# A change to a kernel

A Trainium2 kernel in Tile for eight cores. Each change is traced through the code before it is run; then its result is given, and at the end why.

## The inputs

From the reference program:

~~~python
D_MODEL = 2048
BATCH = 1
SEQ = 256
DEPTH = 1
N_BRANCH = 4
BRANCH_W = D_MODEL // 4
FOX_HEADS = 8
FOX_HD = BRANCH_W // FOX_HEADS
Q_BLOCK = 128
CONV_W = BRANCH_W
CONV_K = 31
GLA_HEADS = 4
GLA_DK = BRANCH_W // 2
GLA_DV = BRANCH_W
GLA_HK = GLA_DK // GLA_HEADS
GLA_HV = GLA_DV // GLA_HEADS
GLA_RANK = 16
GLA_TEMP = 16.0
GLA_CHUNK = 16
POOL_GROUPS = 4
POOL_GW = BRANCH_W // POOL_GROUPS
POOL_WINDOWS = (2, 4, 8, 16)
D_FF = 5632
FFN_K = 3
EPS = 1e-6
IN_SIZES = (BRANCH_W, BRANCH_W, BRANCH_W, FOX_HEADS,
            2 * CONV_W,
            GLA_DK, GLA_DK, GLA_DV, GLA_RANK, GLA_DV,
            BRANCH_W,
            N_BRANCH * D_MODEL)
D_IN = sum(IN_SIZES)
kernel_name = "hybrid_fox_conformer_gla_pool_block"
_first_inputs = setup_float32
_narrow_inputs = setup_float32
~~~

The reference program's inputs, by name, type and shape, before any split over the cores:

~~~text
x: bfloat16 [1, 256, 2048]
norm1_g: bfloat16 [1, 2048]
w_in: bfloat16 [1, 2048, 12824]
fox_fb: bfloat16 [1, 8]
fox_qg: bfloat16 [1, 64]
fox_kg: bfloat16 [1, 64]
conv_dw: bfloat16 [1, 31, 512]
conv_db: bfloat16 [1, 512]
conv_ln_g: bfloat16 [1, 512]
conv_ln_b: bfloat16 [1, 512]
gla_wa: bfloat16 [1, 16, 256]
gla_ba: bfloat16 [1, 256]
gla_og: bfloat16 [1, 512]
pool_w: bfloat16 [1, 4, 128, 128]
pool_scale: bfloat16 [1, 512]
gate_b: bfloat16 [1, 8192]
w_branch: bfloat16 [1, 4, 512, 2048]
w_out: bfloat16 [1, 2048, 2048]
norm2_g: bfloat16 [1, 2048]
ffn_up: bfloat16 [1, 2048, 11264]
ffn_dw: bfloat16 [1, 3, 11264]
ffn_db: bfloat16 [1, 11264]
ffn_down: bfloat16 [1, 5632, 2048]
~~~

## The kernel

This version passes the check below.

~~~python
import numpy as np
import ml_dtypes
import concourse.bass as bass
from concourse import mybir
ALL = ("core_a", "core_b", "hbm")
PAIR = ("core_a", "core_b")
ACTF = mybir.ActivationFunctionType
ALU = mybir.AluOpType
AX = mybir.AxisListType
BF = mybir.dt.bfloat16
F32 = mybir.dt.float32
EPS = 1e-6
R8 = [list(range(8))]
def input_shard_spec():
    return {
        "fox_fb": (None, ALL),
        "conv_dw": (None, None, ALL),
        "conv_db": (None, ALL),
        "gla_wa": (None, None, PAIR),
        "gla_ba": (None, PAIR),
        "gla_og": (None, ALL),
        "w_branch": (None, None, None, ALL),
        "w_out": (None, None, ALL),
        "norm2_g": (None, ALL),
        "ffn_down": (None, None, ALL),
    }
def _consts():
    bf = ml_dtypes.bfloat16
    i = np.arange(128)
    ident = np.eye(128)
    ident2 = (i[:, None] % 64 == np.arange(64)[None, :]).astype(np.float64)
    blk = (i[:, None] // 64 == i[None, :] // 64).astype(np.float64)
    cmask = np.where(i[None, :] <= i[:, None], 0.0, -1e30)
    masks = np.zeros((128, 8, 128))
    for lv in range(1, 8):
        b = 2**lv
        h = b // 2
        masks[:, lv - 1, :] = (
            (i[:, None] // b == i[None, :] // b) & (i[:, None] % b < h) & (i[None, :] % b >= h)
        )
    masks[:, 7, :] = np.eye(128)
    c = np.concatenate([ident, blk, cmask, ident2, masks.reshape(128, 1024)], axis=1).astype(bf)
    pm = np.zeros((4, 128, 3, 128))
    for g, w in enumerate((2, 4, 8, 16)):
        m = np.zeros((256, 256))
        for t in range(256):
            lo = max(t + 1 - w, 0)
            m[lo : t + 1, t] = 1.0 / (t + 1 - lo)
            m[t, t] -= 1.0
        pm[g, :, 0] = m[:128, :128]
        pm[g, :, 1] = m[:128, 128:]
        pm[g, :, 2] = m[128:, 128:]
    return c, pm.reshape(4, 128, 384).astype(bf)
def kernel(tc, ins, outs):
    nc = tc.nc
    V, A, P, T = nc.vector, nc.scalar, nc.gpsimd, nc.tensor
    cst, pmat = _consts()
    cst_d = nc.inline_tensor(cst, name="cst_tab")
    pm_d = nc.inline_tensor(pmat, name="pool_tab")
    win = ins["w_in"]
    x = ins["x"]
    out = outs[0]
    sp = nc.sync.partition_id()
    gp = nc.gpsimd.partition_id()
    with (
        tc.sbuf_pool(name="keep", bufs=1) as kp,
        tc.sbuf_pool(name="ring", bufs=8) as ring,
        tc.sbuf_pool(name="work", bufs=2) as wk,
        tc.psum_pool(name="pmm", bufs=4) as pmm,
        tc.psum_pool(name="psm", bufs=4) as psm,
    ):
        def mm(shape=(128, 512), dt=F32):
            return pmm.tile(list(shape), dt, tag="mm", name="mmt")
        def sm(shape=(128, 512), dt=F32):
            return psm.tile(list(shape), dt, tag="sm", name="smt")
        def chunk(cols=256):
            return ring.tile([128, 16, cols], BF, tag="w", name="wchunk")
        def keep(shape, dt, name, tag=None):
            return kp.tile(list(shape), dt, name=name, tag=tag or name)
        def wt(shape, dt, name, bufs=6):
            kb = int(np.prod(shape[1:])) * (4 if dt == F32 else 2)
            kb = max(64, kb)
            return wk.tile(list(shape), dt, name=name, tag=f"w{kb}", bufs=bufs)
        cs = keep([128, 1472], BF, "cs")
        ident, blk, cmask, ident2 = cs[:, 0:128], cs[:, 128:256], cs[:, 256:384], cs[:, 384:448]
        masks = cs[:, 448:1472]
        xt = keep([128, 2, 2048], BF, "xt", "t8")
        for h in range(2):
            nc.sync.dma_start(out=xt[:, h, :], in_=x[0, h * 128 : (h + 1) * 128, :])
        A.dma_start(out=cs[:, 0:448], in_=cst_d[:, 0:448])
        rowsA = keep([16, 128], BF, "rowsA")
        A.dma_start(out=rowsA[:], in_=ins["norm1_g"][0].rearrange("(k c) -> k c", c=128))
        epsc = keep([128, 1], F32, "epsc")
        V.memset(epsc[:], EPS)
        A.preload_act_table_set("natural_log_exp_and_others")
        ones_bf = keep([128, 128], BF, "ones_bf")
        V.memset(ones_bf[:], 1.0)
        lnones = keep([128, 128], BF, "lnones")
        V.memset(lnones[:], 1.0 / 512.0)
        ones_f = keep([128, 256], F32, "ones_f")
        V.memset(ones_f[:], 1.0)
        u2 = keep([128, 288], BF, "u2")
        V.memset(u2[:, 0:32], 0.0)
        V.memset(u2[:, 284:288], 0.0)
        inflight = []
        pace = [5.5]
        def wdma(dst, src, cost):
            d = nc.sync.dma_start(out=dst, in_=src)
            tot, dep = cost, None
            for prev, pc in reversed(inflight):
                tot += pc
                if tot > pace[0]:
                    dep = prev
                    break
            if dep is not None:
                tc.add_manual_dep(
                    d.ins, dep.ins.name,
                    mybir.DependencyInfo(mybir.DependencyClass.Sync, mybir.DependencyReason.DATA),
                    reason="pace weight loads",
                )
            inflight.append((d, cost))
        def kpc(src):
            return src.rearrange("(k p) c -> p k c", p=128)
        def wcols(dst, c0, n):
            wdma(dst, kpc(win[0, :, bass.ds(c0, n)]), max(0.9, n * (0.0228 if n < 256 else 0.0123)))
        def whalves(dst, src, n):
            for kh in range(2):
                wdma(dst[:, kh * 8 : kh * 8 + 8, :], kpc(src(kh * 1024)), n * 0.00615)
        C1 = chunk()
        pr = sp // 2
        wcols(C1[:, :, 192:208], 3592, 16)
        wcols(C1[:, :, 224:225], sp + 1536, 1)
        wcols(C1[:, :, 128:192], sp * 64 + 3608, 64)
        wcols(C1[:, :, 0:64], pr * 64 + 2568, 64)
        wcols(C1[:, :, 64:128], pr * 64 + 2824, 64)
        V.memset(C1[:, :, 208:224], 0.0)
        C0 = chunk()
        C2 = keep([128, 16, 256], BF, "C2", "t12")
        wcols(C0[:, :, 192:256], sp * 64 + 2056, 64)
        wcols(C0[:, :, 128:192], sp * 64 + 1544, 64)
        wcols(C2[:, :, 0:64], sp * 64 + 3080, 64)
        wcols(C2[:, :, 64:128], pr * 256 - sp * 64 + 3144, 64)
        wcols(C0[:, :, 0:64], sp * 64, 64)
        wcols(C0[:, :, 64:128], sp * 64 + 512, 64)
        wdma(cs[:, 448:1472], cst_d[:, 448:1472], 0.8)
        wcols(C2[:, :, 128:192], sp * 64 + 1024, 64)
        wcols(C2[:, :, 192:256], sp * 64 + 4120, 64)
        Wg = [chunk() for _ in range(4)]
        for n in range(4):
            whalves(Wg[n], lambda k, n=n: win[0, k : k + 1024, bass.ds(sp * 256 + (4632 + n * 2048), 256)], 256)
        wb = chunk()
        wbv = ins["w_branch"][0].rearrange("n (k p) c -> p (n k) c", p=128)
        for kh in range(2):
            wdma(wb[:, kh * 8 : kh * 8 + 8, :], wbv[:, kh * 8 : kh * 8 + 8, :], 1.57)
        wo = chunk()
        whalves(wo, lambda k: ins["w_out"][0, k : k + 1024, :], 256)
        up = ins["ffn_up"]
        pace[0] = 5.0
        WU = []
        for s in range(2):
            w = chunk()
            whalves(w, lambda k, s=s: up[0, k : k + 1024, bass.ds(sp * 704 + s * 5632, 256)], 256)
            WU.append(w)
        for kh in range(2):
            for s in range(2):
                w = ring.tile([128, 8, 384], BF, tag="w", name="wchunk")
                wdma(w[:], kpc(up[0, kh * 1024 : kh * 1024 + 1024, bass.ds(sp * 704 + (256 + s * 5632), 384)]), 2.36)
                WU.append(w)
        wl = keep([128, 16, 128], BF, "wl", "t12")
        for s in range(2):
            wdma(wl[:, :, s * 64 : s * 64 + 64], kpc(up[0, :, bass.ds(sp * 704 + (640 + s * 5632), 64)]), 1.46)
        dnw = ins["ffn_down"][0].rearrange("(r k) c -> k r c", r=8)
        WD = []
        for c in range(3):
            w = chunk()
            for s in range(2):
                i = c * 2 + s
                n = 128 if i < 5 else 64
                wdma(w[0:n, s * 8 : s * 8 + 8, :], dnw[i * 128 : i * 128 + n], 1.6)
            WD.append(w)
        rowsB = keep([32, 128], BF, "rowsB")
        V.memset(rowsB[:], 0.0)
        rowsC = keep([8, 16, 128], BF, "rowsC", "t4c")
        P.memset(rowsC[:], 0.0)
        wa2 = keep([16, 128], BF, "wa2")
        P.dma_start(out=wa2[:, 0:64], in_=ins["gla_wa"][0])
        P.dma_start(out=wa2[:, 64:128], in_=ins["gla_wa"][0])
        P.dma_start(out=rowsB[20:21, 0:64], in_=ins["gla_ba"][:, :])
        P.dma_start(out=rowsB[20:21, 64:128], in_=ins["gla_ba"][:, :])
        P.dma_start(out=rowsB[0:15, :], in_=ins["conv_dw"][0, 0:30, :].rearrange("(j two) c -> j (two c)", two=2))
        P.dma_start(out=rowsB[15:16, 0:64], in_=ins["conv_dw"][0, 30:31, :])
        P.dma_start(out=rowsB[16:17, 0:64], in_=ins["conv_db"][:, :])
        P.dma_start(out=rowsB[17:18, 0:64], in_=ins["gla_og"][:, :])
        P.dma_start(out=rowsC[0:4, 15, :], in_=ins["pool_scale"][0].rearrange("(k c) -> k c", c=128))
        A.dma_start(out=rowsB[19:20, 0:64], in_=ins["fox_qg"][:, :])
        A.dma_start(out=rowsB[19:20, 64:128], in_=ins["fox_kg"][:, :])
        A.dma_start(out=rowsB[21:22, 96:97], in_=ins["fox_fb"][:, :])
        pw = keep([128, 4, 128], BF, "pw")
        P.dma_start(out=pw[:], in_=ins["pool_w"][0].rearrange("g p c -> p g c"))
        pm = keep([128, 3, 128], BF, "pm")
        P.dma_start(
            out=pm[:], in_=pm_d[bass.ds(gp // 2, 1), :, :].rearrange("o p (b c) -> (o p) b c", b=3)
        )
        xown = keep([128, 2, 256], BF, "xown")
        P.dma_start(out=xown[:], in_=x[0, :, bass.ds(gp * 256, 256)].rearrange("(h p) c -> p h c", p=128))
        P.dma_start(
            out=rowsC[0:2, 8:12, :],
            in_=ins["gate_b"][0].rearrange("(n d) -> n d", n=4)[:, bass.ds(gp * 256, 256)].rearrange(
                "n (k c) -> k n c", c=128
            ),
        )
        P.dma_start(out=rowsC[0:4, 12, :], in_=ins["conv_ln_g"][0].rearrange("(k c) -> k c", c=128))
        P.dma_start(out=rowsC[0:4, 13, :], in_=ins["conv_ln_b"][0].rearrange("(k c) -> k c", c=128))
        P.dma_start(out=rowsC[0:2, 14, :], in_=ins["norm2_g"][0].rearrange("(k c) -> k c", c=128))
        for s in range(2):
            P.dma_start(
                out=rowsC[0:5, 3 * s : 3 * s + 3, :],
                in_=ins["ffn_dw"][0, :, bass.ds(gp * 704 + s * 5632, 640)].rearrange("k (i c) -> i k c", c=128),
            )
            P.dma_start(
                out=rowsC[5:6, 0:3, s * 64 : s * 64 + 64],
                in_=ins["ffn_dw"][0:1, :, bass.ds(gp * 704 + (640 + s * 5632), 64)],
            )
            P.dma_start(
                out=rowsC[0:5, 6 + s, :],
                in_=ins["ffn_db"][0, bass.ds(gp * 704 + s * 5632, 640)].rearrange("(k c) -> k c", c=128),
            )
            P.dma_start(
                out=rowsC[5:6, 6, s * 64 : s * 64 + 64], in_=ins["ffn_db"][0:1, bass.ds(gp * 704 + (640 + s * 5632), 64)]
            )
        G = {}
        for nm in ("conv", "fox", "pool", "gla"):
            G[nm] = keep([128, 8, 256], BF, "G" + nm)
        Gy = [keep([128, 8, 256], BF, f"Gy{h}") for h in range(2)]
        Gx = [keep([128, 8, 258], BF, f"Gx{h}") for h in range(2)]
        Gg = [[keep([128, 8, 256], BF, f"Gg{i}") for i in range(3)], [G["conv"], G["fox"], G["pool"]]]
        Gf = Gy
        shared = [G[nm][:] for nm in G] + [g[:] for g in Gy + Gx + Gg[0]]
        with (
            tc.collective(replica_groups=R8, shared_outs=shared, sems=16) as cc,
            tc.manual_schedule(engines={mybir.EngineType.PE, mybir.EngineType.Activation, mybir.EngineType.DVE}),
        ):
            nsem = [0]
            def gather(dst, src):
                s = cc.sems[nsem[0]]
                nsem[0] += 1
                inc = cc.remote_dma_broadcast_einops(dst, src, remote_sem=s, repeat="R p f -> S p R f")
                cc.wait_inc(s, 16, acquire=[dst])
            wps = sm((128, 128))
            def warm(n):
                for _ in range(n):
                    T.matmul(wps[:], lhsT=ones_bf[:], rhs=ones_bf[:], start=True, stop=True)
            warm(44)
            ss1 = keep([128, 4], F32, "ss1")
            rs1 = keep([128, 2], F32, "rs1")
            g1 = keep([128, 16], F32, "g1")
            xn = [keep([128, 2048], BF, "junk", "t4a"), keep([128, 2048], BF, "junk2", "t4b")]
            groups = [(0, 4, V), (4, 7, A), (7, 10, V), (10, 13, A), (13, 16, V)]
            tps = {}
            for n, (k0, k1, eng) in enumerate(groups):
                t = (mm if n < 4 else sm)((128, 4, 256), BF)
                for kt in range(k0, k1):
                    tps[kt] = (t[:, kt - k0, :], eng)
            for h in range(2):
                j = xn[h]
                A.activation(out=j[:, 0:1024], in_=xt[:, h, 0:1024], func=ACTF.Square, accum_out=ss1[:, 2 * h : 2 * h + 1])
                V.scalar_tensor_tensor(
                    out=j[:, 1024:2048], in0=xt[:, h, 1024:2048], scalar=1.0, in1=xt[:, h, 1024:2048],
                    op0=ALU.mult, op1=ALU.mult, accum_out=ss1[:, 2 * h + 1 : 2 * h + 2],
                )
                V.tensor_tensor(
                    out=rs1[:, h : h + 1], in0=ss1[:, 2 * h : 2 * h + 1], in1=ss1[:, 2 * h + 1 : 2 * h + 2], op=ALU.add
                )
                A.activation(out=rs1[:, h : h + 1], in_=rs1[:, h : h + 1], func=ACTF.Ln, scale=1.0 / 2048, bias=epsc[:])
                A.activation(out=rs1[:, h : h + 1], in_=rs1[:, h : h + 1], func=ACTF.Exp, scale=-0.5)
                if h == 0:
                    tgA = sm((128, 16), BF)
                    T.transpose(tgA[:, 0:16], rowsA[:], ident[0:16, 0:16])
                    V.tensor_copy(g1[:], tgA[:, 0:16])
                for q in range(2):
                    V.tensor_scalar(
                        out=j[:, q * 1024 : q * 1024 + 1024], in0=xt[:, h, q * 1024 : q * 1024 + 1024],
                        scalar1=rs1[:, h : h + 1], scalar2=None, op0=ALU.mult,
                    )
                for kt in range(16):
                    T.transpose(
                        tps[kt][0][:, h * 128 : (h + 1) * 128], xn[h][:, kt * 128 : (kt + 1) * 128], ident
                    )
                if h == 0:
                    warm(30)
            hT = keep([128, 16, 256], BF, "hT")
            for kt in range(16):
                src, eng = tps[kt]
                if eng is V:
                    V.tensor_scalar(out=hT[:, kt, :], in0=src, scalar1=g1[:, kt : kt + 1], scalar2=None, op0=ALU.mult)
                else:
                    A.activation(out=hT[:, kt, :], in_=src, func=ACTF.Copy, scale=g1[:, kt : kt + 1])
            def proj(dst, w, c0, n):
                for kt in range(16):
                    T.matmul(dst, lhsT=w[:, kt, c0 : c0 + n], rhs=hT[:, kt, :], start=kt == 0, stop=kt == 15)
            prm = keep([128, 32], F32, "prm")
            prb = keep([128, 16], BF, "prb")
            prc = keep([128, 16, 8], F32, "prc")
            def col(i, a=0, b=128):
                return prm[a:b, i : i + 1]
            def colc(s, i, a=0, b=128):
                return prc[a:b, s, i : i + 1]
            z4 = mm((128, 256))
            proj(z4[0:97, :], C1, 128, 97)
            gaT = wt([16, 256], BF, "gaT")
            A.activation(out=gaT[:], in_=z4[64:80, :], func=ACTF.Copy)
            tgB = sm((128, 32), BF)
            T.transpose(tgB[:, 0:32], rowsB[:], ident[0:32, 0:32])
            V.tensor_copy(prm[:], tgB[:, 0:32])
            V.tensor_copy(prb[:], tgB[:, 0:16])
            xg = sm((128, 256))
            T.matmul(xg[:], lhsT=wa2[:], rhs=gaT[:], start=True, stop=True)
            z2 = mm((128, 256))
            proj(z2[:], C1, 0, 128)
            dwd = keep([128, 16, 64], BF, "dwd")
            P.tensor_tensor(
                out=dwd[:],
                in0=ident2.unsqueeze(1).broadcast_to([128, 16, 64]),
                in1=prb[:].unsqueeze(2).broadcast_to([128, 16, 64]),
                op=ALU.mult,
            )
            def logsig(dst, src, bias, m):
                A.activation(out=dst, in_=src, func=ACTF.Abs, bias=bias)
                A.activation(out=dst, in_=dst, func=ACTF.Exp, scale=-1.0)
                A.activation(out=dst, in_=dst, func=ACTF.Ln, bias=1.0)
                if bias is None or isinstance(bias, float):
                    V.tensor_scalar(out=m, in0=src, scalar1=0.0, scalar2=None, op0=ALU.min)
                else:
                    V.tensor_scalar(out=m, in0=src, scalar1=bias, scalar2=0.0, op0=ALU.add, op1=ALU.min)
                V.tensor_tensor(out=dst, in0=m, in1=dst, op=ALU.subtract)
            gx = wt([128, 256], F32, "gx")
            gmin = wt([128, 256], F32, "gmin")
            logsig(gx[:], xg[:], col(20), gmin[:])
            Bc = keep([128, 256], F32, "Bc")
            V.tensor_tensor_scan(Bc[:], ones_f[:], gx[:], 0.0, op0=ALU.mult, op1=ALU.add)
            qq = keep([128, 256], BF, "qq")
            kk = keep([128, 256], BF, "kk")
            for hf in range(2):
                A.activation(out=qq[hf * 64 : hf * 64 + 64, :], in_=z2[0:64, :], func=ACTF.Copy, scale=0.125)
                A.activation(out=kk[hf * 64 : hf * 64 + 64, :], in_=z2[64:128, :], func=ACTF.Copy)
            Dl = keep([128, 4, 256], F32, "Dl", "t4a")
            for lv in range(8, 0, -1):
                hf, j = (lv - 1) // 4, (lv - 1) % 4
                b = 2**lv
                h = b // 2
                ps = slice(hf * 64, hf * 64 + 64)
                v3 = Bc[ps, :].rearrange("p (n b) -> p n b", b=b)
                d3 = Dl[ps, j, :].rearrange("p (n b) -> p n b", b=b)
                rf = v3[:, :, h - 1 : h].broadcast_to([64, 256 // b, h])
                V.tensor_tensor(out=d3[:, :, 0:h], in0=rf, in1=v3[:, :, 0:h], op=ALU.subtract)
                V.tensor_tensor(out=d3[:, :, h:b], in0=v3[:, :, h:b], in1=rf, op=ALU.subtract)
            z1 = mm((128, 256))
            proj(z1[:], C0, 128, 128)
            ce = wt([64, 256], F32, "ce")
            cmin = wt([64, 256], F32, "cmin")
            logsig(ce[:], z1[64:128, :], 0.0, cmin[:])
            A.activation(out=ce[:], in_=ce[:], func=ACTF.Exp)
            V.tensor_tensor(out=u2[0:64, 30:286], in0=z1[0:64, :], in1=ce[:], op=ALU.mult)
            V.tensor_copy(u2[64:128, 29:285], u2[0:64, 30:286])
            vt = [keep([128, 256], BF, f"vt{h}") for h in range(2)]
            def vproj(c0, c1):
                for h in range(2):
                    zt = mm((128, 128))
                    for kt in range(16):
                        T.matmul(
                            zt[:, 0 : c1 - c0], lhsT=hT[:, kt, h * 128 : (h + 1) * 128], rhs=C2[:, kt, c0:c1],
                            start=kt == 0, stop=kt == 15,
                        )
                    A.activation(out=vt[h][:, c0:c1], in_=zt[:, 0 : c1 - c0], func=ACTF.Copy)
            vproj(0, 128)
            E3 = keep([128, 3, 4, 256], BF, "E3", "t8")
            Ee, QE, KE = E3[:, 0], E3[:, 1], E3[:, 2]
            A.activation(out=Ee, in_=Dl[:], func=ACTF.Exp, scale=1.0 / 16)
            V.tensor_tensor(out=QE, in0=Ee, in1=qq[:].unsqueeze(1).broadcast_to([128, 4, 256]), op=ALU.mult)
            V.tensor_tensor(out=KE, in0=Ee, in1=kk[:].unsqueeze(1).broadcast_to([128, 4, 256]), op=ALU.mult)
            lz = keep([97, 256], F32, "lz")
            zmin = wt([128, 256], F32, "zmin")
            logsig(lz[:], z4[0:97, :], col(21, 0, 97), zmin[0:97, :])
            cv = sm((64, 256))
            for j in range(16):
                T.matmul(cv[:], lhsT=dwd[:, j, :], rhs=u2[:, 2 * j : 2 * j + 256], start=j == 0, stop=j == 15)
            mconv = keep([64, 256], BF, "mconv")
            A.activation(out=mconv[:], in_=cv[:], func=ACTF.Identity, bias=col(16, 0, 64))
            gather(G["conv"][0:64], mconv[:])
            ats = []
            for tb in range(2):
                tsl = slice(tb * 128, tb * 128 + 128)
                at = wt([128, 8, 128], BF, "at", bufs=2)
                for hf in range(2):
                    ap_ = sm((128, 4, 128))
                    ps = slice(hf * 64, hf * 64 + 64)
                    for j in range(4):
                        if hf == 1 and j == 3:
                            T.matmul(ap_[:, j, :], lhsT=kk[ps, tsl], rhs=qq[ps, tsl], start=True, stop=True)
                        else:
                            T.matmul(ap_[:, j, :], lhsT=KE[ps, j, tsl], rhs=QE[ps, j, tsl], start=True, stop=True)
                    V.tensor_tensor(
                        out=at[:, hf * 4 : hf * 4 + 4, :],
                        in0=ap_[:],
                        in1=masks[:, hf * 512 : hf * 512 + 512].rearrange("p (l t) -> p l t", l=4),
                        op=ALU.mult,
                    )
                ats.append(at)
            ax = sm((128, 128))
            T.matmul(ax[:], lhsT=KE[64:128, 3, 0:128], rhs=QE[64:128, 3, 128:256], start=True, stop=True)
            atx = wt([128, 128], BF, "atx")
            A.activation(out=atx[:], in_=ax[:], func=ACTF.Copy)
            z0 = mm((128, 256))
            proj(z0[:], C0, 0, 128)
            sq0 = wt([128, 256], BF, "sq0")
            A.activation(out=sq0[:], in_=z0[:], func=ACTF.Square)
            sr = keep([64, 256], F32, "sr")
            A.activation(out=sr[:], in_=lz[0:64, :], func=ACTF.Exp)
            V.tensor_tensor(out=sr[:], in0=z4[0:64, :], in1=sr[:], op=ALU.mult)
            nfc = keep([1, 256], F32, "nfc")
            V.tensor_tensor_scan(nfc[:], ones_f[0:1, :], lz[96:97, :], 0.0, op0=ALU.mult, op1=ALU.subtract)
            sps = sm((128, 256))
            T.matmul(sps[:], lhsT=blk, rhs=sq0[:], start=True, stop=True)
            frs = wt([128, 256], F32, "frs")
            A.activation(out=frs[:], in_=sps[:], func=ACTF.Ln, scale=1.0 / 64, bias=epsc[:])
            A.activation(out=frs[:], in_=frs[:], func=ACTF.Exp, scale=-0.5)
            qg8 = keep([64, 1], F32, "qg8")
            V.tensor_scalar(out=qg8[:], in0=col(19, 0, 64), scalar1=0.125, scalar2=None, op0=ALU.mult)
            qn = keep([64, 256], BF, "qn")
            kn = keep([64, 256], BF, "kn")
            V.scalar_tensor_tensor(out=qn[:], in0=z0[0:64, :], scalar=qg8[:], in1=frs[0:64, :], op0=ALU.mult, op1=ALU.mult)
            V.scalar_tensor_tensor(
                out=kn[:], in0=z0[64:128, :], scalar=col(19, 64, 128), in1=frs[64:128, :], op0=ALU.mult, op1=ALU.mult
            )
            oT = sm((128, 256))
            for tb in range(2):
                tsl = slice(tb * 128, tb * 128 + 128)
                for lv in range(8):
                    T.matmul(
                        oT[:, tsl], lhsT=vt[tb][:, 0:128], rhs=ats[tb][:, lv, :], start=lv == 0,
                        stop=(lv == 7 and tb == 0),
                    )
            T.matmul(oT[:, 128:256], lhsT=vt[0][:, 0:128], rhs=atx[:], start=False, stop=True)
            sqo = wt([128, 256], BF, "sqo")
            A.activation(out=sqo[:], in_=oT[:], func=ACTF.Square)
            vproj(128, 256)
            sso = sm((64, 256))
            T.matmul(sso[:], lhsT=ones_bf[:, 0:64], rhs=sqo[:], start=True, stop=True)
            gr = wt([64, 256], F32, "gr")
            A.activation(out=gr[:], in_=sso[:], func=ACTF.Ln, scale=1.0 / 128, bias=epsc[0:64])
            A.activation(out=gr[:], in_=gr[:], func=ACTF.Exp, scale=-0.5)
            V.tensor_tensor(out=gr[:], in0=gr[:], in1=sr[:], op=ALU.mult)
            mgla = keep([64, 256], BF, "mgla")
            V.scalar_tensor_tensor(
                out=mgla[:], in0=oT[0:64, :], scalar=col(17, 0, 64), in1=gr[:], op0=ALU.mult, op1=ALU.mult
            )
            gather(G["gla"][0:64], mgla[:])
            pts = []
            for tb in range(2):
                n = (tb + 1) * 128
                sc = sm((128, 256))
                T.matmul(sc[:, :n], lhsT=qn[:, tb * 128 : (tb + 1) * 128], rhs=kn[:, :n], start=True, stop=False)
                T.matmul(sc[:, :n], lhsT=ones_f[0:1, 0:128], rhs=nfc[0:1, :n], start=False, stop=False)
                T.matmul(sc[:, tb * 128 : n], lhsT=ident, rhs=cmask, start=False, stop=True)
                nmx = wt([128, 1], F32, "nmx")
                V.tensor_reduce(out=nmx[:], in_=sc[:, :n], axis=AX.X, op=ALU.max, negate=True)
                pr_t = wt([128, 256], BF, "pr_t")
                sume = wt([128, 1], F32, "sume")
                A.activation(out=pr_t[:, :n], in_=sc[:, :n], func=ACTF.Exp, bias=nmx[:], accum_out=sume[:])
                pts.append((pr_t, sume))
            for tb in range(2):
                n = (tb + 1) * 128
                pr_t, sume = pts[tb]
                V.reciprocal(sume[:], sume[:])
                V.tensor_scalar(out=pr_t[:, :n], in0=pr_t[:, :n], scalar1=sume[:], scalar2=None, op0=ALU.mult)
            mx = sm((64, 256))
            T.matmul(mx[:, 0:128], lhsT=vt[0][:, 192:256], rhs=pm[:, 0, :], start=True, stop=True)
            T.matmul(mx[:, 128:256], lhsT=vt[0][:, 192:256], rhs=pm[:, 1, :], start=True, stop=False)
            T.matmul(mx[:, 128:256], lhsT=vt[1][:, 192:256], rhs=pm[:, 2, :], start=False, stop=True)
            mpool = keep([64, 256], BF, "mpool")
            A.activation(out=mpool[:], in_=mx[:], func=ACTF.Copy)
            gather(G["pool"][0:64], mpool[:])
            gs = keep([128, 2, 8, 128], BF, "gs", "t4b")
            tgC = sm((128, 16, 8), BF)
            for s in range(16):
                T.transpose(tgC[:, s, :], rowsC[:, s, :], ident[0:8, 0:8])
            V.tensor_copy(prc[:], tgC[:])
            hb = keep([128, 4, 8], F32, "hb")
            V.tensor_scalar(out=hb[:], in0=prc[:, 8:12, :], scalar1=0.5, scalar2=None, op0=ALU.mult)
            g2h = keep([128, 8], F32, "g2h")
            V.tensor_scalar(out=g2h[:], in0=prc[:, 14, :], scalar1=0.5, scalar2=None, op0=ALU.mult)
            ident_2 = keep([128, 128], BF, "ident_2")
            V.tensor_scalar(out=ident_2[:], in0=ident, scalar1=2.0, scalar2=None, op0=ALU.mult)
            def gate(h, n):
                zg = mm((128, 2, 128))
                for m in range(2):
                    for kt in range(16):
                        T.matmul(
                            zg[:, m, :], lhsT=Wg[n][:, kt, m * 128 : m * 128 + 128], rhs=hT[:, kt, h * 128 : h * 128 + 128],
                            start=kt == 0, stop=kt == 15,
                        )
                return zg
            def tanh(h, n, zg):
                for m in range(2):
                    A.activation(
                        out=gs[:, h, 2 * n + m, :], in_=zg[:, m, :], func=ACTF.Tanh, scale=0.5, bias=hb[:, n, m : m + 1]
                    )
            def pairup(nm):
                g4 = G[nm][:].rearrange("p (g two) t -> p g two t", two=2)
                V.tensor_copy(g4[64:128, :, 0, :], g4[0:64, :, 1, :])
                return g4[:, :, 0, :]
            cg = pairup("conv")
            osq = keep([128, 2, 4, 256], BF, "osq", "t4c")
            sqc, ob = osq[:, 0], osq[:, 1]
            A.activation(out=sqc, in_=cg, func=ACTF.Square)
            mup = sm((128, 256))
            ex2 = sm((128, 256))
            for g in range(4):
                T.matmul(mup[:], lhsT=lnones[:], rhs=cg[:, g, :], start=g == 0, stop=g == 3)
            for g in range(4):
                T.matmul(ex2[:], lhsT=lnones[:], rhs=sqc[:, g, :], start=g == 0, stop=g == 3)
            zg0 = gate(0, 0)
            pTs = []
            for tb in range(2):
                n = (tb + 1) * 128
                ptp = sm((128, 256), BF)
                for s in range(tb + 1):
                    T.transpose(ptp[:, s * 128 : (s + 1) * 128], pts[tb][0][:, s * 128 : (s + 1) * 128], ident)
                pT = wt([128, 256], BF, "pT")
                V.tensor_copy(pT[:, :n], ptp[:, :n])
                pTs.append(pT)
            mu = wt([128, 256], F32, "mu")
            V.tensor_copy(mu[:], mup[:])
            cvv = wt([128, 256], F32, "cvv")
            V.tensor_tensor(out=cvv[:], in0=mu[:], in1=mu[:], op=ALU.mult)
            V.tensor_tensor(out=cvv[:], in0=ex2[:], in1=cvv[:], op=ALU.subtract)
            V.tensor_scalar(out=cvv[:], in0=cvv[:], scalar1=0.0, scalar2=None, op0=ALU.max)
            A.activation(out=cvv[:], in_=cvv[:], func=ACTF.Ln, bias=epsc[:])
            A.activation(out=cvv[:], in_=cvv[:], func=ACTF.Exp, scale=-0.5)
            fo = sm((64, 256))
            for tb in range(2):
                for s in range(tb + 1):
                    T.matmul(
                        fo[:, tb * 128 : tb * 128 + 128], lhsT=vt[s][:, 128:192], rhs=pTs[tb][:, s * 128 : (s + 1) * 128],
                        start=s == 0, stop=s == tb,
                    )
            mfox = keep([64, 256], BF, "mfox")
            V.tensor_copy(mfox[:], fo[:])
            gather(G["fox"][0:64], mfox[:])
            A.preload_act_table_set("silu_and_others")
            ct = keep([128, 4, 256], F32, "ct", "t4a")
            V.tensor_tensor(out=ct[:], in0=cg, in1=mu[:].unsqueeze(1).broadcast_to([128, 4, 256]), op=ALU.subtract)
            V.tensor_tensor(out=ct[:], in0=ct[:], in1=cvv[:].unsqueeze(1).broadcast_to([128, 4, 256]), op=ALU.mult)
            for g in range(4):
                A.activation(out=ob[:, g, :], in_=ct[:, g, :], func=ACTF.Silu, scale=colc(12, g), bias=colc(13, g))
            zg1 = gate(0, 1)
            tanh(0, 0, zg0)
            pg = pairup("pool")
            op = keep([128, 4, 256], BF, "op")
            for g2 in range(2):
                po = sm((128, 2, 256))
                for g in range(2):
                    T.matmul(po[:, g, :], lhsT=pw[:, g2 * 2 + g, :], rhs=pg[:, g2 * 2 + g, :], start=True, stop=True)
                for g in range(2):
                    V.tensor_scalar(
                        out=op[:, g2 * 2 + g, :], in0=po[:, g, :], scalar1=colc(15, g2 * 2 + g), scalar2=None, op0=ALU.mult
                    )
            tanh(0, 1, zg1)
            tanh(0, 2, gate(0, 2))
            srcs = [(1, ob), (2, pairup("gla")), (0, pairup("fox")), (3, op)]
            tanh(0, 3, gate(0, 3))
            def branch(h):
                ya = wt([128, 2, 128], F32, "ya")
                my = keep([128, 2, 128], BF, f"my{h}")
                for k, (n, o) in enumerate(srcs):
                    br = mm((128, 2, 128))
                    for m in range(2):
                        for g in range(4):
                            T.matmul(
                                br[:, m, :], lhsT=wb[:, n * 4 + g, m * 128 : m * 128 + 128],
                                rhs=o[:, g, h * 128 : h * 128 + 128], start=g == 0, stop=g == 3,
                            )
                    sg = gs[:, h, 2 * n : 2 * n + 2, :]
                    if k == 0:
                        V.scalar_tensor_tensor(out=ya[:], in0=sg, scalar=1.0, in1=br[:], op0=ALU.add, op1=ALU.mult)
                    else:
                        t = wt([128, 2, 128], F32, "brt")
                        V.scalar_tensor_tensor(out=t[:], in0=sg, scalar=1.0, in1=br[:], op0=ALU.add, op1=ALU.mult)
                        dst = my[:] if k == 3 else ya[:]
                        V.tensor_tensor(out=dst, in0=ya[:], in1=t[:], op=ALU.add)
                gather(Gy[h][:], my[:].rearrange("p m t -> p (m t)"))
            x1f = keep([128, 2, 2, 128], F32, "x1f")
            rb = keep([128, 2, 128], F32, "rb")
            identf = keep([128, 128], F32, "identf")
            V.tensor_copy(identf[:], ident)
            def wout(h):
                mxg = keep([128, 258], BF, f"mxg{h}")
                x1 = mm((128, 2, 128))
                for m in range(2):
                    T.matmul(
                        x1[:, m, :], lhsT=xown[:, h, m * 128 : m * 128 + 128], rhs=ident_2[:], start=True, stop=False,
                    )
                    for kt in range(16):
                        T.matmul(
                            x1[:, m, :], lhsT=wo[:, kt, m * 128 : m * 128 + 128],
                            rhs=Gy[h][:, kt // 2, (kt % 2) * 128 : (kt % 2) * 128 + 128], start=False, stop=kt == 15,
                        )
                sqx = wt([128, 2, 128], BF, "sqx")
                A.activation(out=sqx[:], in_=x1[:], func=ACTF.Square, scale=0.5)
                for m in range(2):
                    V.tensor_scalar(
                        out=mxg[:, m * 128 : m * 128 + 128], in0=x1[:, m, :], scalar1=g2h[:, m : m + 1], scalar2=None, op0=ALU.mult
                    )
                sx = sm((128, 2))
                for m in range(2):
                    T.matmul(sx[:, 0:1], lhsT=sqx[:, m, :], rhs=ones_bf[:, 0:1], start=m == 0, stop=m == 1)
                V.tensor_copy(mxg[:, 256:257], sx[:, 0:1])
                V.tensor_tensor(out=mxg[:, 257:258], in0=sx[:, 0:1], in1=mxg[:, 256:257], op=ALU.subtract)
                gather(Gx[h][:], mxg[:])
                A.activation(out=x1f[:, h], in_=x1[:], func=ACTF.Copy, scale=0.5)
            def rstd2(h, dg):
                ss2 = wt([128, 1], F32, "ss2")
                y = wt([128, 1], F32, "yn")
                t = wt([128, 1], F32, "tn")
                I32 = mybir.dt.int32
                V.tensor_reduce(out=ss2[:], in_=Gx[h][:, :, 256:258], axis=AX.XY, op=ALU.add)
                yield
                V.tensor_scalar(out=ss2[:], in0=ss2[:], scalar1=1.0 / 2048, scalar2=EPS, op0=ALU.mult, op1=ALU.add)
                yield
                V.tensor_scalar(
                    out=y[:].bitcast(I32), in0=ss2[:].bitcast(I32), scalar1=1, scalar2=None, op0=ALU.logical_shift_right
                )
                yield
                V.tensor_scalar(
                    out=y[:].bitcast(I32), in0=y[:].bitcast(I32), scalar1=-1, scalar2=0x5F3759DF, op0=ALU.mult, op1=ALU.add
                )
                yield
                for _ in range(3):
                    V.tensor_tensor(out=t[:], in0=y[:], in1=y[:], op=ALU.mult)
                    yield
                    V.scalar_tensor_tensor(out=t[:], in0=t[:], scalar=-0.5, in1=ss2[:], op0=ALU.mult, op1=ALU.mult)
                    yield
                    V.scalar_tensor_tensor(out=y[:], in0=t[:], scalar=1.5, in1=y[:], op0=ALU.add, op1=ALU.mult)
                    yield
                V.tensor_scalar(out=dg, in0=identf[:], scalar1=y[:], scalar2=None, op0=ALU.mult)
            side = []
            def pump(n=1):
                while side and n:
                    n -= 1
                    if next(side[0], 1) == 1:
                        side.pop()
            def rstd2b(h, dg):
                rbp = sm((128, 128))
                T.matmul(rbp[:], lhsT=ones_f[:, 0:128], rhs=dg[:], start=True, stop=True)
                V.tensor_copy(rb[:, h, :], rbp[:])
            ua = keep([128, 11, 258], BF, "ua", "t8")
            V.memset(ua[:, :, 0:2], 0.0)
            gi = [[keep([128, 2, 128], BF, f"gi{h}{c}") for c in range(3)] for h in range(2)]
            for h in range(2):
                V.memset(gi[h][2][64:128, 1, :], 0.0)
            def upw(i, s, kt):
                if i < 2:
                    return WU[s][:, kt, i * 128 : i * 128 + 128]
                if i < 5:
                    return WU[2 + (kt // 8) * 2 + s][:, kt % 8, i * 128 - 256 : i * 128 - 128]
                return wl[:, kt, :]
            def up_mm(h, i):
                ns = 2 if i < 5 else 1
                p = mm((128, 2, 128))
                for s in range(ns):
                    for kt in range(16):
                        T.matmul(
                            p[:, s, :], lhsT=upw(i, s, kt), rhs=Gx[h][:, kt // 2, (kt % 2) * 128 : (kt % 2) * 128 + 128],
                            start=kt == 0, stop=kt == 15,
                        )
                return p
            def up_a(h, i, p):
                ns = 2 if i < 5 else 1
                t0 = h * 128
                V.tensor_tensor(
                    out=ua[:, 2 * i : 2 * i + ns, 2 + t0 : 130 + t0], in0=p[:, 0:ns, :],
                    in1=rb[:, h, :].unsqueeze(1).broadcast_to([128, ns, 128]), op=ALU.mult,
                )
                cav = wt([128, 2, 128], F32, "cav")
                tav = wt([128, 2, 128], F32, "tav")
                if i < 5:
                    parts = [(0, 128, 2 * i, 0, cav[:, 0, :], tav[:, 0, :]), (0, 128, 2 * i + 1, 3, cav[:, 1, :], tav[:, 1, :])]
                else:
                    parts = [
                        (0, 64, 2 * i, 0, cav[0:64, 0, :], tav[0:64, 0, :]),
                        (64, 128, 2 * i, 0, cav[0:64, 1, :], tav[64:128, 0, :]),
                    ]
                for a, b, slot, s0, dst, t in parts:
                    A.activation(
                        out=t, in_=ua[a:b, slot, 2 + t0 : 130 + t0], func=ACTF.Identity, scale=colc(s0 + 2, i, a, b),
                        bias=colc(6 + s0 // 3, i, a, b),
                    )
                return parts, cav
            def up_b(h, i, st):
                parts, cav = st
                t0 = h * 128
                for a, b, slot, s0, dst, t in parts:
                    pump()
                    V.scalar_tensor_tensor(
                        out=t, in0=ua[a:b, slot, 1 + t0 : 129 + t0], scalar=colc(s0 + 1, i, a, b), in1=t,
                        op0=ALU.mult, op1=ALU.add,
                    )
                for a, b, slot, s0, dst, t in parts:
                    pump()
                    V.scalar_tensor_tensor(
                        out=dst, in0=ua[a:b, slot, t0 : 128 + t0], scalar=colc(s0, i, a, b), in1=t, op0=ALU.mult, op1=ALU.add
                    )
            def up_s(h, i, st):
                n = 128 if i < 5 else 64
                cav = st[1]
                sa = wt([128, 128], F32, "sa")
                A.activation(out=sa[0:n, :], in_=cav[0:n, 0, :], func=ACTF.Silu)
                return sa, cav
            def up_c(h, i, sa, cav):
                n = 128 if i < 5 else 64
                V.tensor_tensor(out=gi[h][i // 2][0:n, i % 2, :], in0=sa[0:n, :], in1=cav[0:n, 1, :], op=ALU.mult)
                if i % 2:
                    gather(Gg[h][i // 2][:], gi[h][i // 2][:].rearrange("p m t -> p (m t)"))
            pend = []
            def up_step(h, i, p):
                st = up_a(h, i, p) if p is not None else None
                if pend:
                    ph, pi, pst = pend.pop()
                    up_b(ph, pi, pst)
                    sa, cav = up_s(ph, pi, pst)
                    pump(2)
                    up_c(ph, pi, sa, cav)
                if st:
                    pend.append((h, i, st))
            def down(h):
                dn = mm((128, 256))
                for m in range(2):
                    T.matmul(
                        dn[:, m * 128 : m * 128 + 128], lhsT=x1f[:, h, m, :], rhs=identf[:], start=m == 0, stop=False,
                        skip_group_check=True,
                    )
                for i in range(6):
                    n = 128 if i < 5 else 64
                    w = WD[i // 2]
                    for r in range(8):
                        T.matmul(
                            dn[:], lhsT=Gg[h][i // 2][0:n, r, (i % 2) * 128 : (i % 2) * 128 + 128],
                            rhs=w[0:n, (i % 2) * 8 + r, :], start=False, stop=(i == 5 and r == 7), skip_group_check=True,
                        )
                fin = keep([128, 256], BF, f"fin{h}")
                V.tensor_copy(fin[:], dn[:])
                gather(Gf[h][:], fin[:])
                nc.sync.dma_start(
                    out=out[0, h * 128 : h * 128 + 128, :].rearrange("p (r c) -> p r c", r=8), in_=Gf[h][:]
                )
            branch(0)
            for n in range(3):
                tanh(1, n, gate(1, n))
            wout(0)
            tanh(1, 3, gate(1, 3))
            branch(1)
            dgs = [wt([128, 128], F32, "dg") for _ in range(2)]
            side.append(rstd2(0, dgs[0][:]))
            pump(99)
            p0 = up_mm(0, 0)
            p1 = up_mm(0, 1)
            rstd2b(0, dgs[0])
            up_step(0, 0, p0)
            up_step(0, 1, p1)
            wout(1)
            for i in range(2, 4):
                up_step(0, i, up_mm(0, i))
            up_step(0, 4, up_mm(0, 4))
            p5 = up_mm(0, 5)
            side.append(rstd2(1, dgs[1][:]))
            up_step(0, 5, p5)
            p0 = up_mm(1, 0)
            pump(99)
            rstd2b(1, dgs[1])
            up_step(1, 0, p0)
            for i in range(1, 6):
                up_step(1, i, up_mm(1, i))
            up_step(1, 6, None)
            down(0)
            down(1)
~~~

## The check

Each version is built for the chip and then run in the instruction-level simulator with its race detector on. The run must end, and the outputs must be finite and agree with the reference within bounds. A version can fail by a data race, a semaphore race, a deadlock, NaN or inf, wrong values, a read of memory that it has not written, or a refusal by the build. The simulator fills memory that was never written with NaN and refuses most reads of bytes that still belong to an earlier tile. Tile gives a tile its slot at its first write; tiles of one tag take their slots in the order in which the code first writes them, while other ready work may be reordered; a deadlock over slots is found when the kernel is built.

## Change 1, to the kernel above

~~~diff
--- before.py
+++ after.py
@@ -87,7 +87,7 @@
         xt = keep([128, 2, 2048], BF, "xt", "t8")
         for h in range(2):
             nc.sync.dma_start(out=xt[:, h, :], in_=x[0, h * 128 : (h + 1) * 128, :])
-        A.dma_start(out=cs[:, 0:448], in_=cst_d[:, 0:448])
+        nc.sync.dma_start(out=cs[:, 0:448], in_=cst_d[:, 0:448])
         rowsA = keep([16, 128], BF, "rowsA")
         A.dma_start(out=rowsA[:], in_=ins["norm1_g"][0].rearrange("(k c) -> k c", c=128))
         epsc = keep([128, 1], F32, "epsc")
@@ -175,8 +175,14 @@
             w = chunk()
             for s in range(2):
                 i = c * 2 + s
-                n = 128 if i < 5 else 64
-                wdma(w[0:n, s * 8 : s * 8 + 8, :], dnw[i * 128 : i * 128 + n], 1.6)
+                if i < 5:
+                    wdma(w[:, s * 8 : s * 8 + 8, :], dnw[i * 128 : i * 128 + 128], 1.6)
+                else:
+                    for two in range(2):
+                        wdma(
+                            w[two * 64 : two * 64 + 64, 8:12, :],
+                            dnw[640:704].rearrange("k (g two) c -> two k g c", two=2)[two], 0.4,
+                        )
             WD.append(w)
         rowsB = keep([32, 128], BF, "rowsB")
         V.memset(rowsB[:], 0.0)
@@ -263,9 +269,10 @@
                     tps[kt] = (t[:, kt - k0, :], eng)
             for h in range(2):
                 j = xn[h]
-                A.activation(out=j[:, 0:1024], in_=xt[:, h, 0:1024], func=ACTF.Square, accum_out=ss1[:, 2 * h : 2 * h + 1])
+                q = 1024 + 384 * h
+                A.activation(out=j[:, 0:q], in_=xt[:, h, 0:q], func=ACTF.Square, accum_out=ss1[:, 2 * h : 2 * h + 1])
                 V.scalar_tensor_tensor(
-                    out=j[:, 1024:2048], in0=xt[:, h, 1024:2048], scalar=1.0, in1=xt[:, h, 1024:2048],
+                    out=j[:, q:2048], in0=xt[:, h, q:2048], scalar=1.0, in1=xt[:, h, q:2048],
                     op0=ALU.mult, op1=ALU.mult, accum_out=ss1[:, 2 * h + 1 : 2 * h + 2],
                 )
                 V.tensor_tensor(
@@ -372,6 +379,24 @@
                             start=kt == 0, stop=kt == 15,
                         )
                     A.activation(out=vt[h][:, c0:c1], in_=zt[:, 0 : c1 - c0], func=ACTF.Copy)
+            def gate(h, n):
+                zg = mm((128, 2, 128))
+                for m in range(2):
+                    for kt in range(16):
+                        T.matmul(
+                            zg[:, m, :], lhsT=Wg[n][:, kt, m * 128 : m * 128 + 128], rhs=hT[:, kt, h * 128 : h * 128 + 128],
+                            start=kt == 0, stop=kt == 15,
+                        )
+                return zg
+            def tanh(h, n, zg):
+                for m in range(2):
+                    A.activation(
+                        out=gs[:, h, 2 * n + m, :], in_=zg[:, m, :], func=ACTF.Tanh, scale=0.5, bias=hb[:, n, m : m + 1]
+                    )
+            def pairup(nm):
+                g4 = G[nm][:].rearrange("p (g two) t -> p g two t", two=2)
+                V.tensor_copy(g4[64:128, :, 0, :], g4[0:64, :, 1, :])
+                return g4[:, :, 0, :]
             vproj(0, 128)
             E3 = keep([128, 3, 4, 256], BF, "E3", "t8")
             Ee, QE, KE = E3[:, 0], E3[:, 1], E3[:, 2]
@@ -432,6 +457,17 @@
             V.scalar_tensor_tensor(
                 out=kn[:], in0=z0[64:128, :], scalar=col(19, 64, 128), in1=frs[64:128, :], op0=ALU.mult, op1=ALU.mult
             )
+            gs = keep([128, 2, 8, 128], BF, "gs", "t4b")
+            tgC = sm((128, 16, 8), BF)
+            for s in range(16):
+                T.transpose(tgC[:, s, :], rowsC[:, s, :], ident[0:8, 0:8])
+            V.tensor_copy(prc[:], tgC[:])
+            hb = keep([128, 4, 8], F32, "hb")
+            V.tensor_scalar(out=hb[:], in0=prc[:, 8:12, :], scalar1=0.5, scalar2=None, op0=ALU.mult)
+            g2h = keep([128, 8], F32, "g2h")
+            V.tensor_scalar(out=g2h[:], in0=prc[:, 14, :], scalar1=0.5, scalar2=None, op0=ALU.mult)
+            ident_2 = keep([128, 128], BF, "ident_2")
+            V.tensor_scalar(out=ident_2[:], in0=ident, scalar1=2.0, scalar2=None, op0=ALU.mult)
             oT = sm((128, 256))
             for tb in range(2):
                 tsl = slice(tb * 128, tb * 128 + 128)
@@ -444,6 +480,10 @@
             sqo = wt([128, 256], BF, "sqo")
             A.activation(out=sqo[:], in_=oT[:], func=ACTF.Square)
             vproj(128, 256)
+            cg = pairup("conv")
+            osq = keep([128, 2, 4, 256], BF, "osq", "t4c")
+            sqc, ob = osq[:, 0], osq[:, 1]
+            A.activation(out=sqc, in_=cg, func=ACTF.Square)
             sso = sm((64, 256))
             T.matmul(sso[:], lhsT=ones_bf[:, 0:64], rhs=sqo[:], start=True, stop=True)
             gr = wt([64, 256], F32, "gr")
@@ -480,39 +520,6 @@
             mpool = keep([64, 256], BF, "mpool")
             A.activation(out=mpool[:], in_=mx[:], func=ACTF.Copy)
             gather(G["pool"][0:64], mpool[:])
-            gs = keep([128, 2, 8, 128], BF, "gs", "t4b")
-            tgC = sm((128, 16, 8), BF)
-            for s in range(16):
-                T.transpose(tgC[:, s, :], rowsC[:, s, :], ident[0:8, 0:8])
-            V.tensor_copy(prc[:], tgC[:])
-            hb = keep([128, 4, 8], F32, "hb")
-            V.tensor_scalar(out=hb[:], in0=prc[:, 8:12, :], scalar1=0.5, scalar2=None, op0=ALU.mult)
-            g2h = keep([128, 8], F32, "g2h")
-            V.tensor_scalar(out=g2h[:], in0=prc[:, 14, :], scalar1=0.5, scalar2=None, op0=ALU.mult)
-            ident_2 = keep([128, 128], BF, "ident_2")
-            V.tensor_scalar(out=ident_2[:], in0=ident, scalar1=2.0, scalar2=None, op0=ALU.mult)
-            def gate(h, n):
-                zg = mm((128, 2, 128))
-                for m in range(2):
-                    for kt in range(16):
-                        T.matmul(
-                            zg[:, m, :], lhsT=Wg[n][:, kt, m * 128 : m * 128 + 128], rhs=hT[:, kt, h * 128 : h * 128 + 128],
-                            start=kt == 0, stop=kt == 15,
-                        )
-                return zg
-            def tanh(h, n, zg):
-                for m in range(2):
-                    A.activation(
-                        out=gs[:, h, 2 * n + m, :], in_=zg[:, m, :], func=ACTF.Tanh, scale=0.5, bias=hb[:, n, m : m + 1]
-                    )
-            def pairup(nm):
-                g4 = G[nm][:].rearrange("p (g two) t -> p g two t", two=2)
-                V.tensor_copy(g4[64:128, :, 0, :], g4[0:64, :, 1, :])
-                return g4[:, :, 0, :]
-            cg = pairup("conv")
-            osq = keep([128, 2, 4, 256], BF, "osq", "t4c")
-            sqc, ob = osq[:, 0], osq[:, 1]
-            A.activation(out=sqc, in_=cg, func=ACTF.Square)
             mup = sm((128, 256))
             ex2 = sm((128, 256))
             for g in range(4):
@@ -537,6 +544,7 @@
             V.tensor_scalar(out=cvv[:], in0=cvv[:], scalar1=0.0, scalar2=None, op0=ALU.max)
             A.activation(out=cvv[:], in_=cvv[:], func=ACTF.Ln, bias=epsc[:])
             A.activation(out=cvv[:], in_=cvv[:], func=ACTF.Exp, scale=-0.5)
+            A.preload_act_table_set("silu_and_others")
             fo = sm((64, 256))
             for tb in range(2):
                 for s in range(tb + 1):
@@ -547,15 +555,8 @@
             mfox = keep([64, 256], BF, "mfox")
             V.tensor_copy(mfox[:], fo[:])
             gather(G["fox"][0:64], mfox[:])
-            A.preload_act_table_set("silu_and_others")
-            ct = keep([128, 4, 256], F32, "ct", "t4a")
-            V.tensor_tensor(out=ct[:], in0=cg, in1=mu[:].unsqueeze(1).broadcast_to([128, 4, 256]), op=ALU.subtract)
-            V.tensor_tensor(out=ct[:], in0=ct[:], in1=cvv[:].unsqueeze(1).broadcast_to([128, 4, 256]), op=ALU.mult)
-            for g in range(4):
-                A.activation(out=ob[:, g, :], in_=ct[:, g, :], func=ACTF.Silu, scale=colc(12, g), bias=colc(13, g))
+            pg = pairup("pool")
             zg1 = gate(0, 1)
-            tanh(0, 0, zg0)
-            pg = pairup("pool")
             op = keep([128, 4, 256], BF, "op")
             for g2 in range(2):
                 po = sm((128, 2, 256))
@@ -565,8 +566,14 @@
                     V.tensor_scalar(
                         out=op[:, g2 * 2 + g, :], in0=po[:, g, :], scalar1=colc(15, g2 * 2 + g), scalar2=None, op0=ALU.mult
                     )
-            tanh(0, 1, zg1)
-            tanh(0, 2, gate(0, 2))
+            ct = keep([128, 4, 256], F32, "ct", "t4a")
+            V.tensor_tensor(out=ct[:], in0=cg, in1=mu[:].unsqueeze(1).broadcast_to([128, 4, 256]), op=ALU.subtract)
+            V.tensor_tensor(out=ct[:], in0=ct[:], in1=cvv[:].unsqueeze(1).broadcast_to([128, 4, 256]), op=ALU.mult)
+            for g in range(4):
+                A.activation(out=ob[:, g, :], in_=ct[:, g, :], func=ACTF.Silu, scale=colc(12, g), bias=colc(13, g))
+            zg2 = gate(0, 2)
+            for n, z in enumerate((zg0, zg1, zg2)):
+                tanh(0, n, z)
             srcs = [(1, ob), (2, pairup("gla")), (0, pairup("fox")), (3, op)]
             tanh(0, 3, gate(0, 3))
             def branch(h):
@@ -739,13 +746,15 @@
                         dn[:, m * 128 : m * 128 + 128], lhsT=x1f[:, h, m, :], rhs=identf[:], start=m == 0, stop=False,
                         skip_group_check=True,
                     )
+                g2 = Gg[h][2][:].rearrange("p (g two) t -> p g two t", two=2)
+                V.tensor_copy(g2[64:128, :, 0, 128:256], g2[0:64, :, 1, 128:256])
                 for i in range(6):
-                    n = 128 if i < 5 else 64
                     w = WD[i // 2]
-                    for r in range(8):
+                    for r in range(8 if i < 5 else 4):
+                        slot = r if i < 5 else 2 * r
                         T.matmul(
-                            dn[:], lhsT=Gg[h][i // 2][0:n, r, (i % 2) * 128 : (i % 2) * 128 + 128],
-                            rhs=w[0:n, (i % 2) * 8 + r, :], start=False, stop=(i == 5 and r == 7), skip_group_check=True,
+                            dn[:], lhsT=Gg[h][i // 2][:, slot, (i % 2) * 128 : (i % 2) * 128 + 128],
+                            rhs=w[:, (i % 2) * 8 + r, :], start=False, stop=(i == 5 and r == 3), skip_group_check=True,
                         )
                 fin = keep([128, 256], BF, f"fin{h}")
                 V.tensor_copy(fin[:], dn[:])
@@ -770,10 +779,10 @@
             wout(1)
             for i in range(2, 4):
                 up_step(0, i, up_mm(0, i))
-            up_step(0, 4, up_mm(0, 4))
-            p5 = up_mm(0, 5)
+            p4 = up_mm(0, 4)
             side.append(rstd2(1, dgs[1][:]))
-            up_step(0, 5, p5)
+            up_step(0, 4, p4)
+            up_step(0, 5, up_mm(0, 5))
             p0 = up_mm(1, 0)
             pump(99)
             rstd2b(1, dgs[1])
~~~

### Trace

1. The hunks, in order.
 - `cs[:, 0:448]` loads from the sync queue instead of the scalar queue.
 - `WD[2]`, i = 5: two DMAs fill partitions 0:64 and 64:128 of slots 8:12, instead of partitions 0:64 of slots 8:16.
 - First norm: the Square split moves to `q = 1024 + 384 * h` (1024, then 1408); touches `xn`, `xt`, `ss1`.
 - Definitions of `gate`, `tanh`, `pairup` move up.
 - `gs` (t4b), `tgC` (tag sm), `prc`, `hb`, `g2h`, `ident_2` move before `oT`.
 - `pairup("conv")` and the Square into `osq` (t4c) move after `vproj(128, 256)`; the old block goes.
 - The Silu table preload moves before `fo`.
 - `pairup("pool")`, `op`, `ct` (t4a), Silu and `tanh` are reordered; three gate tiles wait together in tag mm.
 - `down`: a VectorE copy into `Gg[h][2]`, and four 128-row matmuls for i = 5.
 - `rstd2(1)` enters `side` one step earlier.

2. `cs`. Does a reader lose its order? Every reader (`ident`, `blk`, `ident2`, `cmask`) reads the same tile, and Tile puts the wait on the DMA's writes whichever queue issues it. The Trainium skill (DMA: Bandwidth & Descriptors) says plain loads from SP and ACT are both HWDGE on the same 16 engines. No operand changes.

3. `WD[2]` shapes. `dnw` is [704, 8, 256], so `dnw[640:704]` is [64, 8, 256]. The rearrange gives [2, 64, 4, 256], and `[two]` leaves [64, 4, 256]. The destination `w[two*64:two*64+64, 8:12, :]` is [64, 4, 256]. Partition 0:64 of slot 8+g holds rank 2g; partition 64:128 holds rank 2g+1. Slots 12:16 stay unwritten: are they read? The i = 5 loop has r = 0..3 and reads `(i % 2) * 8 + r` = 8..11. They are not. The SBUF side steps partitions only in dim 0.

4. The lhsT of that product. `g2[64:128, :, 0, 128:256]` is slot 2g, upper half, columns 128:256; the source is slot 2g+1, lower half. In the matmul r = 0 reads slot 0, r = 1 slot 2, r = 3 slot 6. Rows 0:64 carry rank 2r and rows 64:128 rank 2r+1, matching step 3. Ranks 0..7 each appear once. For i = 4, the columns are 0:128 of all eight slots, which the copy leaves alone. In columns 128:256 the lower half of slot 2r+1 is only read by the copy.

5. Can a remote write race with that copy? `gather(Gg[h][2][:], ...)` runs at i = 5 with its own semaphore and `cc.wait_inc(s, 16, acquire=[dst])`, and the copy reads and writes the acquired tile later in the text. The overwritten bytes are the zeros of `V.memset(gi[h][2][64:128, 1, :], 0.0)`, already arrived by then. `Gg[1][2]` is `G["pool"]`; could a fast core send while this core still reads the pool branch? The sender needs `Gx[1]` from every core, hence this core's `branch(1)`, hence `op`, hence the `pg` matmuls. Ordered. No later gather targets either tile.

6. Legality of the copy: one SBUF input, so it is not itself the two-input instruction of VectorE's quadrant hazard; start partitions 0 and 64; input and output partitions are disjoint. The PE matmuls read after it through Tile's tracking. `stop=(i == 5 and r == 3)` falls on the last matmul.

7. Norm split. For h = 0 the pieces are 0:1024 and 1024:2048; for h = 1, 0:1408 and 1408:2048. They cover 2048 once, with accumulators in separate columns of `ss1`. The later `for q in range(2)` reuses the name after its last use, and the next h resets it.

8. Names. `tanh` reads `gs` and `hb` as closures, first called in the loop over `(zg0, zg1, zg2)`, long after both exist. `prc` has no reader before its moved write. `g2` in `down` is local.

9. t4c: does `osq` overwrite `rowsC` early? The sixteen `T.transpose(tgC[:, s, :], rowsC[:, s, :], ...)` precede `oT` on PE. Square into `sqc` comes later and waits for rowsC's release by those reads. PE reaches them without that Square, so there is no cycle. t4b: `gs` is first written at `tanh`, after `xn[1]` was transposed. t4a: `ct` is written after `Ee` has read `Dl`.

10. Slots of sm (four). Around the move the order is ap(1,0), ap(1,1), ax, sps, tgC, oT, sso, sc0, sc1, mx, mup, ex2, ptp0, ptp1, fo, po0, po1. tgC takes the slot freed by VectorE's mask product; oT the next; sso after the `atx` copy; sc0 after `frs`; sc1 after the `prc` copy; mx after `gr`'s Ln; mup after `mgla`; ex2 after the first softmax. Then ptp0 follows sc1's Exp, ptp1 `mpool`, fo the first `pT` copy, po0 the second `pT` copy, po1 the `mu` copy. Each release precedes the new tile's first need in its own engine's order.

11. Could `pairup("conv")` on VectorE block its own input? It waits for the conv gather; each core's `mconv` needs only `cv`, earlier on PE, and its ACT copy. ScalarE's Square waits for the pairup; `gr` follows. VectorE's items before the pairup (kn, prc, hb, g2h, ident_2) need only sps and tgC. So `mgla`, now behind the pairup, is delayed but reachable. `pairup("pool")` waits for `mpool`, sent before it on every core without needing it.

12. Slots of mm (four). The two last `vproj` tiles are emptied by ACT copies before the gates matter. zg0, zg1 and zg2 use three slots; gate(0,3) takes the fourth, and the `br` tiles wait for the tanhs. ACT's order is Silu, tanh 0..2, tanh 3. Silu needs `ct`, which follows `op` on VectorE; `op` needs po, which PE issues after zg1. None needs a later mm tile, so this closes.

13. Activation tables. After the `cvv` Exp no printed ACT instruction intervenes before Silu, since `mfox` is a VectorE copy; the preload keeps its place in ACT's sequence. The early Square of `sqc` uses what the skill's ScalarE page calls cheap filler functions, and `sq0` uses the same function there.

14. `rstd2(1)`. `up_step(0, 4, p4)` drains i = 3 with 2+2+2 = 6 pumps, and `up_step(0, 5, ...)` drains i = 4 with 6 more: 12 of 14 `next` calls. `pump(99)` finishes, writing `dgs[1]` before `rstd2b(1, ...)`. Its first reduction waits for `Gx[1]`, sent in `wout(1)`, before this on every core and with no dependence on `up_step(0, 4)`. Tag w64 has six slots: the three tiles of h = 0 are finished and three more fit. Removing early p5 only shortens an mm lifetime.

15. Weighing. No fault was followed to a failure. The riskiest access is the copy into the gathered upper half of `Gg[h][2]`, closed by `cc.wait_inc(s, 16, acquire=[dst])` and by the matching `(g two)` split of weight and activation. Next is the earlier pairup of conv on the in-order VectorE, closed because `mconv` needs nothing after it. The forecast is that it passes; the remaining doubt is the builder's unprinted handling of gather waits and slots.

Verdict before the run: it passes the check (chance of passing: 89 in 100).

### Result

The version passed the check.

## Why change 1 passed

A near version deadlocked:

~~~text
concourse.bass_interp.DeadlockException: Deadlock detected!
Tile smt_729 (needed by I-730, InstMatmult from kernel.py::506) is waiting for a slot of tag 'sm' of pool 'psm' (bufs=4); all of that tag's slots are held by smt_638, smt_697, smt_707, smt_716.
Tile osq_695 (needed by I-696, InstActivation from kernel.py::475) is waiting for a slot of tag 't4c' of pool 'keep' (bufs=1); all of that tag's slots are held by rowsC_197.
Tile wchunk_174 (needed by I-175, InstDMACopy from kernel.py::108) is waiting for a slot of tag 'w' of pool 'ring' (bufs=8); all of that tag's slots are held by wchunk_150, wchunk_151, wchunk_152, wchunk_153, wchunk_162, wchunk_165, wchunk_168, wchunk_171.
[cut]
~~~

From that version to this one:

~~~diff
--- before.py
+++ after.py
@@ -458,4 +458,15 @@
                 out=kn[:], in0=z0[64:128, :], scalar=col(19, 64, 128), in1=frs[64:128, :], op0=ALU.mult, op1=ALU.mult
             )
+            gs = keep([128, 2, 8, 128], BF, "gs", "t4b")
+            tgC = sm((128, 16, 8), BF)
+            for s in range(16):
+                T.transpose(tgC[:, s, :], rowsC[:, s, :], ident[0:8, 0:8])
+            V.tensor_copy(prc[:], tgC[:])
+            hb = keep([128, 4, 8], F32, "hb")
+            V.tensor_scalar(out=hb[:], in0=prc[:, 8:12, :], scalar1=0.5, scalar2=None, op0=ALU.mult)
+            g2h = keep([128, 8], F32, "g2h")
+            V.tensor_scalar(out=g2h[:], in0=prc[:, 14, :], scalar1=0.5, scalar2=None, op0=ALU.mult)
+            ident_2 = keep([128, 128], BF, "ident_2")
+            V.tensor_scalar(out=ident_2[:], in0=ident, scalar1=2.0, scalar2=None, op0=ALU.mult)
             oT = sm((128, 256))
             for tb in range(2):
@@ -516,15 +527,4 @@
             for g in range(4):
                 T.matmul(ex2[:], lhsT=lnones[:], rhs=sqc[:, g, :], start=g == 0, stop=g == 3)
-            gs = keep([128, 2, 8, 128], BF, "gs", "t4b")
-            tgC = sm((128, 16, 8), BF)
-            for s in range(16):
-                T.transpose(tgC[:, s, :], rowsC[:, s, :], ident[0:8, 0:8])
-            V.tensor_copy(prc[:], tgC[:])
-            hb = keep([128, 4, 8], F32, "hb")
-            V.tensor_scalar(out=hb[:], in0=prc[:, 8:12, :], scalar1=0.5, scalar2=None, op0=ALU.mult)
-            g2h = keep([128, 8], F32, "g2h")
-            V.tensor_scalar(out=g2h[:], in0=prc[:, 14, :], scalar1=0.5, scalar2=None, op0=ALU.mult)
-            ident_2 = keep([128, 128], BF, "ident_2")
-            V.tensor_scalar(out=ident_2[:], in0=ident, scalar1=2.0, scalar2=None, op0=ALU.mult)
             zg0 = gate(0, 0)
             pTs = []
~~~

The easiest place to break was tag `t4c`, with `bufs=1`: `osq` can be first written only after `rowsC` is released. `rowsC` is last read by the sixteen `T.transpose(tgC[:, s, :], rowsC[:, s, :], ...)`. PE, ScalarE and VectorE are under `tc.manual_schedule`, so each keeps the written order. Here the transposes stand before `oT` on PE, and the Square into `sqc` comes later on ScalarE, so the release needs nothing from the Square.

The near version keeps the early Square but leaves the transposes after the `ex2` matmuls. Its message says `osq_695` (InstActivation) waits for `t4c`, held by `rowsC_197`. ScalarE therefore stops at the Square, ahead of `gr`. PE stops at `smt_729`, likely `mx`, with the four `sm` slots held, likely by `oT`, `sso`, `sc0` and `sc1`, whose remaining readers stand behind the Square on ScalarE or, on VectorE as with `mgla` reading `oT`, behind the product that waits for ScalarE's `gr`. The transposes that would free `rowsC` lie further along PE; even past `mx`, `ex2` reads `sqc`. The `wchunk_174` wait is likely a consequence. The rule is the stated one that a tile takes its slot at first write; the cycle comes from code and message. In the kernel before change 1 the transposes also preceded the Square.

On a chip. No chip run of this version is shown, and a pass in the simulator leaves that open.

The trace in hindsight. The forecast was right. Step 9 decided it: the transposes "precede `oT` on PE", and Square waits for `rowsC`; step 10's list, with `mx` after `sc1`, matches the four holders in the message.

Step 11, "need only sps and tgC": `kn` also reads `z0` and `col(19)`, and `ident_2` reads `ident`. Also "`mconv` needs only `cv`": it reads `bias=col(16, 0, 64)` too. Both are produced earlier, so the order holds.

Step 13, "what the skill's ScalarE page calls cheap filler functions": that list names relu, copy, identity and abs, not Square.

Step 14's 14 `next` calls and 12 pumps recount correctly. Its last sentence, "Removing early p5 only shortens an mm lifetime", is false: `side.append` issues no instruction, so in both versions the matmuls of `up_mm(0, 5)` come after `up_step(0, 4, ...)` and directly before `up_step(0, 5, ...)`, and no mm lifetime is shortened by that edit. Step 15 ranks the `Gg[h][2]` copy as riskiest; the near run points to `t4c`. The pass settles the doubt over gather waits and slots in the simulator.

To carry over. When a first write into a one-slot tag is moved earlier under a manual schedule, check that the last readers of the tile holding that slot also come earlier on their engine, ahead of anything that waits on the moved write.
